# A change to a kernel

A Trainium2 kernel in raw Bass. Each change is traced through the code before it is run; then its result is given, and at the end why.

## The inputs

From the reference program:

~~~python
D_MODEL = 2048
BATCH = 1
SEQ = 256
DEPTH = 1
CHUNK = 64
PLE_DIM = 256
DN_HEADS = 16
DN_HEAD_DIM = 128
DN_WIDTH = DN_HEADS * DN_HEAD_DIM
SHORT_CONV = 4
CONV_CH = D_MODEL
CONV_KERNEL = 31
N_BRANCHES = 2
EPS = 1e-6
IN_SIZES = (3 * DN_WIDTH,
            DN_WIDTH,
            DN_HEADS,
            DN_HEADS,
            2 * CONV_CH,
            CONV_CH,
            N_BRANCHES * D_MODEL)
IN_COLS = sum(IN_SIZES)
N_HEADS = 16
QK_NOPE_DIM = 128
ROPE_DIM = 64
V_HEAD_DIM = 128
Q_LORA_RANK = 512
KV_LORA_RANK = 512
MLA_WIDTH = N_HEADS * V_HEAD_DIM
CONV_WIDTH = D_MODEL
CONV_K = 3
ROPE_THETA = 10000.0
RMS_EPS = 1e-6
BLOCK_Q = 128
IN_SPLIT = [
    Q_LORA_RANK,
    KV_LORA_RANK,
    ROPE_DIM,
    MLA_WIDTH,
    CONV_WIDTH,
    CONV_WIDTH,
    CONV_WIDTH,
    CONV_WIDTH,
    D_MODEL,
    D_MODEL,
]
IN_TOTAL = sum(IN_SPLIT)
_drawn_inputs = setup_inputs
def setup_inputs(seed=0):
    out = dict(first_inputs(seed))
    for name, value in second_inputs(seed + 1).items():
        if name != "x":
            out[name + "_2"] = value
    return out
def setup_inputs(seed=0):
    import zlib
    import numpy as np
    out = dict(_drawn_inputs(seed))
    spreads = {}
    factors = {'b_gate': 8.0,
     'b_dw': 2.892,
     'ln_b': 6.536,
     'pre_norm_g_2': 2.822,
     'q_a_norm_g_2': 8.0,
     'kv_a_norm_g_2': 8.0,
     'post_norm_g_2': 5.432}
    for name, (base, spread) in spreads.items():
        noise = np.random.default_rng([zlib.crc32(name.encode()), seed]).standard_normal(out[name].shape)
        drawn = base * np.exp(spread * noise) if base else spread * noise
        out[name] = __import__('jax').numpy.asarray(drawn.astype(out[name].dtype))
    for name, factor in factors.items():
        out[name] = (out[name] * factor).astype(out[name].dtype)
    return out
~~~

## The kernel

This version passes the check below. Parts that the changes do not touch are left out, as marked.

~~~python
from contextlib import ExitStack
import concourse.bass as bass
from concourse import mybir
ALU = mybir.AluOpType
ACT = mybir.ActivationFunctionType
AX = mybir.AxisListType
F32 = mybir.dt.float32
F32R = mybir.dt.float32r
I32 = mybir.dt.int32
P = 128
TOK = 256
TT = TOK // P
D = 2048
KT = D // P
NB = 512
NJ = D // NB
CT = NB // P
# ... lines 18 to 27 left out
HEADS, DK = 16, 128
SEQ_CHUNK = 64
GH = 4
TURNS = [h for m in range(GH // 2) for h in (m, m + GH // 2)]
TAPS = 31
LEVELS = 5
NCH = TOK // SEQ_CHUNK
SCAN = 2 * (NCH - 1)
CHUNK_ROWS = [slice(c * SEQ_CHUNK, (c + 1) * SEQ_CHUNK) for c in range(TOK // 2 // SEQ_CHUNK)]
SHORT = 4
# ... lines 38 to 65 left out
R_DW, R_BDW, R_LNG, R_LNB, R_GPRE, R_GPRE2, R_CW2, R_SC = 0, 31, 32, 33, 34, 35, 36, 40
N_ROWS = R_SC + 3 * SHORT
# ... lines 68 to 84 left out
ROW_SLOT = P // KT
SLOT_GAINS, SLOT_SC = R_LNG // ROW_SLOT, R_SC // ROW_SLOT
N_GAINS = R_CW2 + 3 - R_LNG
SLOTS = SLOT_SC + 2
AT_ROWS2 = N_ROWS % ROW_SLOT * KT
# ... lines 90 to 95 stand in the diff
LN_SILU, LN_GATE, LN_HI, LN_LO = (9, 15, 19, 23), (10, 16, 19, 24), (11, 17, 20, 25), (14, 18, 22, 26)
PARTS = 64 / D
class Phase:
    def __init__(self, k0, h0, b0, iters, halves, blocks):
        self.k0, self.h0, self.b0, self.iters = k0, h0, b0, iters
# ... lines 101 to 142 left out
class Chain:
    def __init__(self, eng, sem):
        self.eng, self.sem, self.n = eng, sem, 0
    def inc(self, ins):
        ins.then_inc(self.sem, 1)
        self.n += 1
    def wait(self, lag=0):
        if self.n > lag:
            self.eng.wait_ge(self.sem, self.n - lag)
    def link(self, ins):
        self.inc(ins)
        self.wait()
    def step(self):
        self.eng.sem_inc(self.sem, 1)
        self.n += 1
        self.wait()
# ... lines 159 to 163 left out
def build_layer(nc, t, out):
# ... lines 165 to 167 left out
    def sem(name):
        if name not in sems:
            sems[name] = ctx.enter_context(nc.semaphore(name))
        return sems[name]
# ... lines 172 to 189 left out
    with ctx:
# ... lines 191 to 195 left out
        lvl = sb("lvl", [P, LEVELS, SEQ_CHUNK])
        m1u = sb("m1u", [P, SEQ_CHUNK])
        tri_c, ident_c = sb("tri_c", [P, SEQ_CHUNK]), sb("ident_c", [P, SEQ_CHUNK])
        ones_mean = sb("ones_mean", [P, P])
        pc = sb("pc", [P, KT, N_ROWS])
# ... lines 201 to 256 left out
        with ExitStack() as st:
            s1 = lambda n, shape, dt=F32: sb(n, shape, dt, st)
            praw = s1("praw", [P, TT, NB])
            cpad = s1("cpad", [P, GH, SHORT - 1 + TOK])
            cy = s1("cy", [P, GH, TOK])
            cth = s1("cth", [P, TT, NB])
            qtok, qd = s1("qtok", [P, TT, GH, DK]), s1("qd", [P, TT, GH, DK])
            ktok, kb = s1("ktok", [P, TT, GH, DK]), s1("kb", [P, TT, GH, DK])
            kbe, ke = s1("kbe", [P, TT, GH, DK]), s1("ke", [P, TT, GH, DK])
            vb = s1("vb", [P, TT, GH, DK])
            sz = s1("sz", [P, TT, GH, DK])
            wq4 = s1("wq4", [P, 3, GH, SHORT])
# ... lines 269 to 274 left out
            decT, xs, bf, uinv, tinv = [s1(n, [P, TT, GH, SEQ_CHUNK]) for n in ("decT", "xs", "bf", "uinv", "tinv")]
            qkT = s1("qkT", [P, TT, GH, SEQ_CHUNK])
            state = s1("state", [P, GH, DK])
            oh, ol = s1("oh", [P, GH, TOK], F32R), s1("ol", [P, GH, TOK], F32R)
            gm, us, wT, otok, osq = xs, qd, kbT, qT, kT
        with ExitStack() as st:
            gy = sb("gy", [P, TT, D], F32, st)
# ... lines 282 to 330 left out
        acc_free = [sem("acc0_free"), sem("acc1_free")]
        def used(ph, hl, i=0):
# ... lines 333 to 424 left out
        def _(pool):
# ... lines 426 to 430 left out
            pool.sem_inc(sem("mask_ready"), 1)
            c.link(g.memset(neg_half[:], -0.5))
            def rsqrt(dst, src, scale, ready, value, post=None, half=None, square=None):
                pool.wait_ge(ready, value)
# ... lines 435 to 442 left out
                pool.sem_inc(sem("rstd_ready"), 1)
# ... lines 444 to 464 left out
            pool.sem_inc(sem("mask_ready"), 1)
# ... lines 466 to 483 left out
            c.wait()
            pool.sem_inc(sem("mask_ready"), 1)
            def bias(i):
                pool.dma_start(bgt[:, 0, :], t["b_gate"][0, bass.ds(i * NB, NB)].partition_broadcast(P)).then_inc(sem("bias_landed"), 16)
                pool.dma_start(bgt[:, 1, :], t["b_gate"][0, bass.ds(i * NB + D, NB)].partition_broadcast(P)).then_inc(sem("bias_landed"), 16)
# ... lines 489 to 520 left out
            def columns_k(i, first):
# ... lines 522 to 527 left out
                pool.sem_inc(sem("cols_ready"), 1)
            def delta_norm(d):
# ... lines 530 to 533 left out
                pool.sem_inc(sem("o_rstd"), 1)
            def delta_out(d):
                pool.wait_ge(sem("oT_lo"), 2 * (d + 1))
# ... lines 537 to 610 left out
            pool.sem_inc(sem("mask_ready"), 1)
            rsqrt(stat[:, 48:50], stat[:, 44:46], 1.0 / LORA, acc_free[0], freed(PH["QA"], 0))
            rsqrt(stat[:, 50:52], stat[:, 46:48], 1.0 / LORA, acc_free[1], freed(PH["KVA"], 0))
            pool.sem_inc(sem("ost_free"), 1)
            pool.sem_inc(sem("ct_free"), 1)
            c.restart()
            for i in range(NJ):
                pool.wait_ge(sem("ost_ready"), i + 1)
                c.step()
                pool.dma_start(o_dram[bass.ds(i, 1)].rearrange("a p n -> p (a n)"), ost[:].rearrange("p t h d -> p (t h d)")).then_inc(sem("o_out"), 16)
                pool.wait_ge(sem("o_out"), i * 16 + 16)
                pool.sem_inc(sem("ost_free"), 1)
                pool.wait_ge(sem("c_lo"), i + 1)
                c.step()
                for n, r in enumerate((r1h, r1l)):
                    pool.dma_start(cT_dram[n, bass.ds(i, 1)].rearrange("a p n -> p (a n)"),
                                   r[:, 2 * CT:3 * CT].rearrange("p a b -> p (a b)")).then_inc(sem("cT_out"), 16)
                pool.wait_ge(sem("cT_out"), i * 32 + 32)
                pool.sem_inc(sem("ct_free"), 1)
# ... lines 630 to 643 left out
        def _(act):
# ... lines 645 to 655 left out
            def sig(ins, name, value):
                ins.then_inc(sem(name), 1)
                act.wait_ge(sem(name), value)
# ... lines 659 to 667 left out
            def x_hi(m):
                stationary_hi(r1h, 2 * m, m % 4, [pc[:, 2 * m + q, R_GPRE:R_GPRE + 1] for q in range(2)],
# ... lines 670 to 679 left out
            def decays_softplus():
# ... lines 681 to 685 left out
                act.sem_inc(sem("table_ready"), 1)
            def decays_exp():
# ... lines 688 to 691 left out
                act.sem_inc(sem("table_ready"), 1)
            def decays_kend():
                act.wait_ge(sem("prep_ready"), PREP_KEND)
                c.link(A(kend[:], kend[:], ACT.Exp))
                act.sem_inc(sem("table_ready"), 1)
            def rope_sines():
# ... lines 698 to 700 left out
                act.sem_inc(sem("table_ready"), 1)
# ... lines 702 to 709 left out
            def upad_copy(i):
# ... lines 711 to 713 left out
                const = lambda a, r: pc[:, bass.ds(i * CT + a, 1), r:r + 1].rearrange("p a n -> p (a n)")
# ... lines 715 to 719 left out
            def gate_tanh(kind, tile, ph, bl, i, value):
                act.wait_ge(acc_free[kind], freed(ph, bl, i))
                sig(A(tile[:], tile[:], ACT.Tanh, scale=0.5), f"gate{kind}_ready", value)
# ... lines 723 to 795 left out
            def own(ph, hl, i, first):
                for n, (evac, _, pad, (_, conv_end), silu, back) in enumerate(OWN):
                    if hl == back + 1 and n < 2:
                        dst = (qtok, ktok)[n]
# ... lines 800 to 804 left out
                        sig(A(cy[:].rearrange("p h n -> p (h n)"), dst[:].rearrange("p t h d -> p (t h d)"), ACT.Square),
                            "qk_sq", i * 2 + (n + 1))
                for n, (evac, _, pad, (_, conv_end), silu, back) in enumerate(OWN):
# ... lines 808 to 813 left out
                    if hl == pad:
                        act.wait_ge(sem("ch_tr"), i * 3 + (n + 1))
                        act.wait_ge(sem("conv4_done"), i * 3 + (n + 1))
                        b = OWN_BANKS[n]
                        c.inc(nc.scalar.copy(cpad[:, 0:2, SHORT - 1:], X[:, b].rearrange("p (a b) -> p a b", a=2)))
                        sig(nc.scalar.copy(cpad[:, 2:4, SHORT - 1:], X[:, b + 1].rearrange("p (a b) -> p a b", a=2)),
                            "cpad_ready", i * 3 + (n + 1))
                    if hl == silu and n < 2:
                        act.wait_ge(sem("conv4_done"), i * 3 + (n + 2))
                        if n:
                            act.wait_ge(sem("tok_tr"), i * 2 + n)
                        sig(A(cth[:].rearrange("p t n -> p (t n)"), cy[:].rearrange("p h n -> p (h n)"), ACT.Tanh, scale=0.5),
# ... lines 826 to 832 stand in the diff
                        for h in range(GH):
                            ins = A(cy[:, h], cpad[:, h, 0:TOK], ACT.Copy, scale=wq4[:, n, h, 0:1])
                            if h < GH - 1:
                                c.inc(ins)
                        sig(ins, "tap0_ready", n + 1)
# ... lines 838 to 845 left out
            def delta(hl, dv):
                if hl == 1:
                    bank_copies(kT, (0, 1), "kT_tr", dv, "kT_ready")
                if hl == 2:
                    act.wait_ge(sem("decay_done"), dv(1, 1))
# ... lines 851 to 862 stand in the diff
                        ins = A(vb[:, x, h], X[:, 1, h * DK:(h + 1) * DK], ACT.Copy, scale=dcol[:, 6, x, h:h + 1])
                        if h < GH - 1:
                            c.inc(ins)
                    sig(ins, "vb_ready", dv(2, x + 1))
                if hl == 5:
                    act.wait_ge(sem("tinv_tr"), dv(1, 1))
                    sig(nc.scalar.copy(tinv[:].rearrange("p t h i -> p (t h i)"), X[:, 2]), "tinv_ready", dv(1, 1))
                if hl == 16:
                    bank_copies(us, (0, 1), "uw_done", dv, "uw_ready", 4)
                    for n, r in enumerate(CHUNK_ROWS):
                        act.wait_ge(sem("uw_done"), dv(4, TT + n + 1))
                        sig(nc.scalar.copy(wT[:, :, :, r].rearrange("p t h i -> p (t h) i"), X[:, 2 + n].rearrange("p (m i) -> p m i", i=SEQ_CHUNK)),
                            "uw_ready", dv(4, TT + n + 1))
                if hl in (18, 20, 22, 24):
# ... lines 877 to 879 left out
                    for h in (0, GH // 2):
                        ins = nc.scalar.copy(otok[rows, x, h:h + GH // 2].rearrange("p h d -> p (h d)"), X[out_rows[h], 1, h * DK:(h + GH // 2) * DK])
# ... lines 882 to 884 left out
                    c.wait()
# ... lines 886 to 895 left out
                if hl == 30:
                    act.wait_ge(sem("oT_tr"), dv(1, 1))
                    for q in range(2):
                        sig(A(oh[:, 2 * q:2 * q + 2], X[:, q].rearrange("p (a b) -> p a b", a=2), ACT.Copy, scale=pc2[:, R2_DN:R2_DN + 1]),
                            "oT_hi", dv(2, q + 1))
            ph = PH["QKVZ"]
            def ln_value(step):
# ... lines 903 to 907 left out
                for a in (2 * n % CT, 2 * n % CT + 1):
                    kt = CT * q + a
                    if n < 2:
                        ins = A(lnsq[:, a], y[:, kt], ACT.Identity, scale=pc[:, kt, R_LNG:R_LNG + 1], bias=pc[:, kt, R_LNB:R_LNB + 1])
# ... lines 912 to 959 left out
            def transposed_hi(banks, dst, tr, tr_value, name, value, scale):
                act.wait_ge(sem(tr), tr_value)
                for q in range(2):
                    sig(A(dst(q), X[:, banks[q]].rearrange("p (a b) -> p a b", a=2), ACT.Copy, scale=scale), name, value - 1 + q)
# ... lines 964 to 1002 left out
            def projected(n):
# ... lines 1004 to 1006 left out
                c.wait()
# ... lines 1008 to 1048 left out
            def first_hi(x):
# ... lines 1050 to 1053 left out
                for kt in range(CT):
                    cols = slice(x * P, (x + 1) * P)
                    ins = A(r2h[:, kt, cols], X[:, kt // 2, kt % 2 * TOK + x * P:kt % 2 * TOK + (x + 1) * P], ACT.Copy, scale=pc[:, kt, R_GPRE2:R_GPRE2 + 1])
# ... lines 1057 to 1195 left out
        def _(dve):
            c = Chain(dve, sem("dve_order"))
            V = nc.vector
            TC2 = TT * GH
            def sig(ins, name, value):
                ins.then_inc(sem(name), 1)
                dve.wait_ge(sem(name), value)
# ... lines 1203 to 1211 left out
            def over(ap, n):
                return ap.unsqueeze(2).to_broadcast([P, ap.shape[1], n])
            def rep(ap, n):
                return ap.unsqueeze(1).to_broadcast([P, n, ap.shape[1]])
            th = lambda tile: tile[:].rearrange("p t h d -> p (t h) d")
            col = lambda k: dcol[:, k].rearrange("p t h -> p (t h)")
            flat = lambda tile: tile[:].rearrange("p a b -> p (a b)")
            banks = lambda b: X[:, b:b + 2].rearrange("p b (h d) -> p (b h) d", h=GH)
            chunks = lambda b: X[:, b].rearrange("p (m d) -> p m d", d=SEQ_CHUNK)
            def gated(dst, tanh, s, done, free):
                dve.wait_ge(w_used, done)
                for x in range(TT):
                    V.scalar_tensor_tensor(dst(x), tanh(x), 1.0, acc[:, s, x], ALU.add, ALU.mult).then_inc(acc_free[s], 1)
                dve.wait_ge(acc_free[s], free)
            dve.sem_inc(lo_ready, LO_CREDIT)
            c.inc(V.memset(upad[:, :, 0:TAPS - 1], 0.0))
            c.wait()
            dve.sem_inc(sem("conv_done"), 1)
# ... lines 1230 to 1235 left out
            sig(V.tensor_tensor(stat[:, 0:2], stat[:, 40:42], stat[:, 42:44], ALU.add), "square_ready", SQ_X)
            dve.wait_ge(sem("rows_tr"), TR_GAINS)
            c.link(V.tensor_copy(pc[:, :, R_LNG:R_LNG + N_GAINS], X[:, 3, 0:N_GAINS * KT].rearrange("p (r k) -> p k r", k=KT)))
            dve.sem_inc(sem("prep_ready"), 1)
# ... lines 1240 to 1242 left out
            def rope_angles():
# ... lines 1244 to 1248 left out
                c.link(V.tensor_scalar(f(1), f(0), 1.0 / TWO_PI, MAGIC, ALU.mult, ALU.add))
                c.link(V.tensor_scalar(f(1), f(1), -MAGIC, None, ALU.add))
                c.link(V.scalar_tensor_tensor(f(2), f(1), -TWO_PI_1, f(0), ALU.mult, ALU.add))
                c.link(V.scalar_tensor_tensor(f(2), f(1), -TWO_PI_2, f(2), ALU.mult, ALU.add))
                c.link(V.scalar_tensor_tensor(f(2), f(1), -TWO_PI_3, f(2), ALU.mult, ALU.add))
                c.link(V.tensor_scalar(f(2), f(2), PI_BELOW, -PI_BELOW, ALU.min, ALU.max))
                dve.sem_inc(sem("prep_ready"), 1)
            def rope_cosines():
# ... lines 1257 to 1259 left out
                c.link(V.tensor_scalar(ct, ct, -2.0, 1.0, ALU.mult, ALU.add))
            def columns():
                dve.wait_ge(sem("rows_tr"), TR_ROWS)
                c.inc(V.tensor_copy(pc[:, :, 0:R_LNG], X[:, 0, 0:R_LNG * KT].rearrange("p (r k) -> p k r", k=KT)))
                c.inc(V.tensor_copy(pc[:, :, R_SC:N_ROWS], X[:, 1, 0:(N_ROWS - R_SC) * KT].rearrange("p (r k) -> p k r", k=KT)))
                c.link(V.tensor_copy(pc2[:], X[:, 1, (N_ROWS - R_SC) * KT:(N_ROWS - R_SC) * KT + N_ROWS2]))
                c.inc(V.tensor_scalar(pc[:, :, R_DW:R_DW + TAPS], pc[:, :, R_DW:R_DW + TAPS], 0.5, None, ALU.mult))
                c.inc(V.tensor_scalar(lnh[:], pc[:, :, R_LNG:R_LNG + 2], 0.5, None, ALU.mult))
                c.link(V.tensor_scalar(pc2[:, R2_DN:R2_DN + 1], pc2[:, R2_DN:R2_DN + 1], 0.5, None, ALU.mult))
                dve.sem_inc(sem("prep_ready"), 1)
            def stationary_lo(hi, lo, kt, src, gain, ready, value):
                dve.wait_ge(sem(ready), value)
# ... lines 1272 to 1277 left out
            def x_lo(m):
                sig(stationary_lo(r1h, r1l, 2 * m, X[:, m % 4], lambda kt: pc[:, kt, R_GPRE:R_GPRE + 1], "op_hi", 2 * OP_HT + m + 1), "op_lo", 2 * OP_HT + m + 1)
# ... lines 1280 to 1290 left out
            def decays_in():
# ... lines 1292 to 1296 left out
                c.link(V.tensor_tensor(a_in, ba[:, :, HEADS:2 * HEADS], rep(ba_const[:, 1, :], TT), ALU.add))
# ... lines 1298 to 1300 left out
                dve.sem_inc(sem("prep_ready"), 1)
            def decays_log():
                dve.wait_ge(sem("table_ready"), TABLE_SOFTPLUS)
                c.link(V.tensor_scalar(beta[:], ba_tmp[:, 0], 0.5, 0.5, ALU.mult, ALU.add))
                c.inc(V.tensor_scalar(hbeta[:], beta[:], 0.5, None, ALU.mult))
                c.link(V.tensor_tensor(ba_tmp[:, 5], ba_tmp[:, 5], ba_tmp[:, 4], ALU.add))
                c.link(V.scalar_tensor_tensor(glog[:], ba_tmp[:, 5], -1.0, rep(ba_const[:, 0, :], TT), ALU.mult, ALU.mult))
                dve.sem_inc(sem("prep_ready"), 1)
            def decays_end():
# ... lines 1310 to 1314 left out
                dve.sem_inc(sem("prep_ready"), 1)
            def glu(ph, bl, i, sg_free, value):
                dve.wait_ge(acc_free[0], sg_free)
                if value is not None:
                    dve.wait_ge(sem("uT_tr"), value)
                gated(lambda x: u[:, x], lambda x: sg[:, x], 1, used(ph, 8 * bl + 7, i), freed(ph, bl, i))
            def gate_bias(kind, ph, bl, i, value):
                dve.wait_ge(sem("bias_landed"), 32 * value)
                dve.wait_ge(w_used, used(ph, 8 * bl + 7, i))
                for x in range(TT):
                    V.tensor_tensor((gtA, gtB)[kind][:, x], acc[:, kind, x], bgt[:, kind, :], ALU.add).then_inc(acc_free[kind], 1)
            def tap(k, cur, src, w, out):
                c.wait(tap.apart - 1)
                win = src[..., k:k + TOK]
                c.inc(V.scalar_tensor_tensor(out if k == TAPS - 1 else cur, win, w[:, k:k + 1], cur, ALU.mult, ALU.add))
            def conv_steps(steps, slot, first, last):
                n, m = len(steps), last - first + 1
                if first <= slot <= last:
                    for k, a, i in steps[n * (slot - first) // m:n * (slot - first + 1) // m]:
                        tap(k, ycur[:, a], upad[:, a], pcw[:, a, :], y[:, bass.ds(i * CT + a, 1)].rearrange("p a n -> p (a n)"))
# ... lines 1335 to 1357 left out
            with dve.Fori(0, ph.iters) as i:
                steps = [(k, a, i) for k in range(1, TAPS) for a in range(CT)]
                tap.apart = CT
                for hl in range(ph.hn):
                    ahead(ph, hl, i)
                    if hl == 0:
                        c.link(V.tensor_copy(pcw[:], pc[:, bass.ds(i * CT, CT), 0:TAPS + 1]))
# ... lines 1365 to 1370 left out
                    conv_steps(steps, hl, 4, 31)
                c.wait()
                dve.sem_inc(sem("conv_done"), 1)
# ... lines 1374 to 1376 left out
            LAST = NJ - 1
            steps = [(k, a, LAST) for k in range(1, TAPS) for a in range(CT)]
            tap.apart = CT
            for hl in range(ph.hn):
                ahead(ph, hl)
                if hl == 0:
                    c.link(V.tensor_copy(pcw[:], pc[:, LAST * CT:, 0:TAPS + 1]))
# ... lines 1384 to 1390 left out
                conv_steps(steps, hl, 4, 44)
# ... lines 1392 to 1397 left out
            row4 = rep(rows[:], CT)
# ... lines 1399 to 1405 left out
            for hl in range(ph.hn):
# ... lines 1407 to 1409 left out
                conv_steps(steps, 16 + hl, 4, 44)
                if 16 + hl == 44:
                    c.wait()
                    dve.sem_inc(sem("conv_done"), 1)
                if hl == LN_MEAN + 2:
# ... lines 1415 to 1443 stand in the diff
                    if hl == back + 2 and n < 2:
# ... lines 1445 to 1468 stand in the diff
                if hl == 3:
                    dve.wait_ge(sem("B_done"), dv(1, 1))
                    dve.wait_ge(sem("decT_ready"), dv(1, 1))
                    sig(V.tensor_tensor(th(bf), chunks(2), th(decT), ALU.mult), "bf_ready", dv(1, 1))
                    c.inc(V.tensor_tensor(th(decT), th(decT), rep(tri_c[:], TC2), ALU.mult))
                    c.link(V.tensor_tensor(th(xs), th(bf), rep(m1u[:], TC2), ALU.mult))
                    sig(V.tensor_tensor(th(uinv), rep(ident_c[:], TC2), th(xs), ALU.subtract), "uinv_ready", dv(1, 1))
                if hl == 4:
                    dve.wait_ge(sem("qdT_tr"), dv(1, 1))
                    sig(V.tensor_copy(th(qdT), banks(2)), "qdT_ready", dv(1, 1))
                if hl == 5:
                    dve.wait_ge(sem("qk_done"), dv(1, 1))
                    sig(V.tensor_tensor(th(qkT), chunks(0), th(decT), ALU.mult), "qkT_ready", dv(1, 1))
                def v_silu(x):
                    dve.wait_ge(sem("cth_ready"), dv(3, 3))
                    at = slice(x * P, (x + 1) * P)
                    v = flat(cth).rearrange("p (h n) -> p h n", h=GH)[:, :, at]
                    sig(V.scalar_tensor_tensor(v, v, 1.0, cy[:, :, at], ALU.add, ALU.mult), "v_ready", dv(2, x + 1))
                for l in range(LEVELS):
                    if hl == 6 + 2 * l:
                        dve.wait_ge(sem("lx_done"), dv(LEVELS, l + 1))
                        sig(V.tensor_tensor(th(xs), chunks(0), rep(lvl[:, l, :], TC2), ALU.mult), "xs_ready", dv(LEVELS, l + 1))
                    if hl == 7 + 2 * l:
                        dve.wait_ge(sem("ly_done"), dv(LEVELS, l + 1))
                        s = 4 << l
                        late = lambda ap: ap.rearrange("p m (b s) -> p (m b) s", s=s)[:, :, s // 2:]
                        early = lambda ap: ap.rearrange("p m (b s) -> p (m b) s", s=s)[:, :, 0:s // 2]
                        ins = V.tensor_tensor(late(th(uinv)), late(th(uinv)), late(chunks(0)), ALU.subtract)
                        if l < LEVELS - 1:
                            c.inc(ins)
# ... lines 1499 to 1506 stand in the diff
                        dve.wait_ge(sem("scan_done"), dv(SCAN, 2 * n))
                        for h in (0, GH // 2):
                            v = us[rows, x, h:h + GH // 2].rearrange("p h d -> p (h d)")
                            ins = V.tensor_tensor(v, v, X[out_rows[h], 0, h * DK:(h + GH // 2) * DK], ALU.subtract)
                            if h == 0:
                                c.inc(ins)
                        sig(ins, "scan_ready", dv(SCAN, 2 * n))
                        c.wait()
                    if hl == 18 + 2 * n and n < NCH - 1:
# ... lines 1516 to 1518 left out
                        else:
                            for h in range(GH):
                                ins = V.scalar_tensor_tensor(state[:, h], state[:, h], degl[:, x, n % 2, h:h + 1],
                                                             X[:, 0, h * DK:(h + 1) * DK], ALU.mult, ALU.add)
                                if h < GH - 1:
                                    c.inc(ins)
                            sig(ins, "scan_ready", dv(SCAN, 2 * n + 1))
                            c.wait()
                if hl == 25:
                    dve.wait_ge(sem("o_sq"), dv(2, 1))
                    sig(V.tensor_reduce(col(11), th(osq), AX.X, ALU.add), "o_square", dv(1, 1))
# ... lines 1530 to 1536 stand in the diff
                                                   oh[:, 2 * q:2 * q + 2].bitcast(F32), ALU.mult, ALU.subtract), "oT_lo", dv(2, q + 1))
            dve.wait_ge(sem("gate_out"), 32 * NJ)
            dve.wait_ge(sem("mask_ready"), MASK_LVL)
            c.link(V.memset(cpad[:, :, 0:SHORT - 1], 0.0))
            dve.sem_inc(sem("conv4_done"), 1)
            for hl in range(ph.hn):
# ... lines 1543 to 1553 left out
                if hl == 4:
# ... lines 1555 to 1557 left out
                    c.wait()
                    dve.sem_inc(sem("once_ready"), 1)
                if hl in LN_NORM:
                    ln_norm(LN_NORM.index(hl))
                if hl in LN_SILU:
                    q = LN_SILU.index(hl)
                    dve.wait_ge(sem("ln_value"), 2 * CT * (q + 1))
                    sig(V.scalar_tensor_tensor(q4(y, q), lnt[:], 1.0, lnsq[:], ALU.add, ALU.mult), "ln_silu", q + 1)
# ... lines 1566 to 1584 left out
            def branch_b(j):
                dve.wait_ge(sem(f"tile_landed{j % 2}"), 16 * (j // 2 + 1))
                gated(lambda x: gy[:, x, j * NB:(j + 1) * NB], lambda x: gth[j % 2][:, x].rearrange("p h d -> p (h d)"),
                      j % 2, used(ph, 8 * j + 7), freed(ph, j))
                dve.sem_inc(sem("gy_ready"), 1)
# ... lines 1590 to 1597 stand in the diff
                gated(lambda x: mtmp[:, x], lambda x: gth[j % 2][:, x].rearrange("p h d -> p (h d)"), j % 2,
                      used(PH["YA"], 8 * j + 7), freed(PH["YA"], j))
                sig(V.tensor_tensor(mtmp, mtmp, gy[:, :, j * NB:(j + 1) * NB], ALU.add), "m_ready", OP_M + j + 1)
            def merged_lo(hi, lo, j, base):
                for q in range(2):
# ... lines 1603 to 1616 left out
            def mix_gain(j):
                js = slice(j * NB, (j + 1) * NB)
                dve.wait_ge(acc_free[j % 2], freed(PH["MIX"], j))
                c.link(V.tensor_tensor(mix[:, :, js], mix[:, :, js], rep(gpost[:, js], TT), ALU.mult))
# ... lines 1621 to 1633 left out
            sig(V.tensor_reduce(stat[:, 4:6], squares(16), AX.X, ALU.add), "square_ready", SQ_MIX)
# ... lines 1635 to 1639 left out
            def residual(j):
                js = slice(j * NB, (j + 1) * NB)
                dve.wait_ge(sem(f"tile_landed{j % 2}"), 64 + 16 * (j // 2 + 1))
                c.inc(V.scalar_tensor_tensor(mix[:, 0, js], mix[:, 0, js], stat[:, 6:7], xres[:, j % 2, 0], ALU.mult, ALU.add))
                sig(V.scalar_tensor_tensor(mix[:, 1, js], mix[:, 1, js], stat[:, 7:8], xres[:, j % 2, 1], ALU.mult, ALU.add), "op_ready", j + 1)
# ... lines 1645 to 1657 left out
            def ple(j):
                js = slice(j * NB, (j + 1) * NB)
                dve.wait_ge(sem("tanh_ready"), TANH_PLE + j + 1)
                for x in range(TT):
                    V.scalar_tensor_tensor(e[:, x, js], pth[:, x], 1.0, e[:, x, js], ALU.add, ALU.mult).then_inc(acc_free[j % 2], 1)
                dve.wait_ge(acc_free[j % 2], freed(ph, j))
                dve.sem_inc(sem("ple_gated"), 1)
            gained = lambda j: e[:, :, j * NB:(j + 1) * NB] if j < NJ - 1 else xres[:, 0]
            def ple_gain(j):
                js = slice(j * NB, (j + 1) * NB)
                c.link(V.tensor_tensor(gained(j), e[:, :, js], rep(gple[:, js], TT), ALU.mult))
# ... lines 1669 to 1681 left out
            def ple_last(x):
# ... lines 1683 to 1686 left out
                V.scalar_tensor_tensor(e[:, x, last], pth[:, x], 1.0, e[:, x, last], ALU.add, ALU.mult).then_inc(acc_free[1], 1)
                dve.wait_ge(acc_free[1], freed(ph, NJ - 1) - (TT - 1) + x)
                dve.sem_inc(sem("tile0_dve") if x == 0 else sem("ple_gated"), 1)
            def last_gain(x):
                c.link(V.tensor_tensor(xres[:, 0, x], e[:, x, last], gple[:, last], ALU.mult))
            def row_sum(x):
                dve.wait_ge(sem("row_sq"), ROWS_PLE - TT + x + 1)
                sig(V.tensor_reduce(stat[:, 8 + x:9 + x], squares(24)[:, x:x + 1], AX.X, ALU.add), "square_ready", SQ_PLE + x)
            def x2_part(x, j):
                js = slice(j * NB, (j + 1) * NB)
                return V.scalar_tensor_tensor(mix[:, x, js], gained(j)[:, x], stat[:, 10 + x:11 + x], mix[:, x, js], ALU.mult, ALU.add)
# ... lines 1698 to 1700 left out
            def first_lo(x):
                for kt in range(CT):
# ... lines 1703 to 1708 left out
                    ins = V.scalar_tensor_tensor(r2l[:, kt, cols], X[:, kt // 2, kt % 2 * TOK + x * P:kt % 2 * TOK + (x + 1) * P],
                                                 pc[:, kt, R_GPRE2:R_GPRE2 + 1], r2h[:, kt, cols].bitcast(F32), ALU.mult, ALU.subtract)
# ... lines 1711 to 1716 left out
            def h2_lo(j):
                lo_block(r2h, r2l, j, lambda kt: pc[:, kt, R_GPRE2:R_GPRE2 + 1], OP_H2)
# ... lines 1719 to 1734 left out
            def rope(x1, x2, dst, cos, sin, t1, t2):
# ... lines 1736 to 1740 left out
                c.link(V.tensor_tensor(dst[..., ROPE // 2:], t1, t2, ALU.add))
            def scaled(tile, at, rstd_value, value):
                dve.wait_ge(sem("rstd_ready"), rstd_value)
                c.inc(V.tensor_scalar(tile[:, 0], tile[:, 0], stat[:, at:at + 1], None, ALU.mult))
                sig(V.tensor_scalar(tile[:, 1], tile[:, 1], stat[:, at + 1:at + 2], None, ALU.mult), "op_ready", OP_LAT - OP_X1 + value)
            gain = lambda kt: pc2[:, kt:kt + 1]
            for hl in range(PH["QA"].hn):
# ... lines 1748 to 1754 left out
                if hl == 7:
                    dve.wait_ge(sem("row_sq"), ROWS_PLE + TT * NJ)
                    sig(V.tensor_reduce(stat[:, 12:14], squares(32), AX.X, ALU.add), "square_ready", SQ_X2)
# ... lines 1758 to 1782 left out
            def conv_branch(i):
                dve.wait_ge(sem("bz_tr"), i + 1)
                c.wait()
# ... lines 1786 to 1788 left out
                dve.sem_inc(sem("c_ready"), 1)
# ... lines 1790 to 1792 left out
            for i in range(ph.iters):
                for hl in range(ph.hn):
# ... lines 1795 to 1805 left out
                    if hl == 5:
# ... lines 1807 to 1811 left out
                        dve.sem_inc(sem("qr_ready"), 1)
# ... lines 1813 to 1835 left out
                    if hl in (27, 28):
                        dve.wait_ge(sem("u2_ready"), i + 1)
                        steps = [(k, a) for k in range(TAPS2) for a in range(CT)]
                        for k, a in steps[6 * (hl - 27):6 * (hl - 26)]:
                            c.wait(CT - 1)
                            win, w = u2pad[:, a, k:k + TOK], wc2[:, a, k:k + 1]
# ... lines 1842 to 1896 left out
            def out_gain(j):
                js = slice(j * NB, (j + 1) * NB)
                dve.wait_ge(acc_free[j % 2], freed(PH["OUT"], j))
                c.link(V.tensor_tensor(outst[:, :, js], outst[:, :, js], rep(gpost2[:, js], TT), ALU.mult))
# ... lines 1901 to 1909 left out
            def last_gain(x):
                js = slice((NJ - 1) * NB, NJ * NB)
                dve.wait_ge(acc_free[1], freed(ph, NJ - 1) - (TT - 1) + x)
                sig(V.tensor_reduce(stat[:, 60 + x:61 + x], squares(52)[:, x:x + 1], AX.X, ALU.add), "square_ready", SQ_OUT + x)
                c.link(V.tensor_tensor(outst[:, x, js], outst[:, x, js], gpost2[:, js], ALU.mult))
            def finished(x, j):
                js = slice(j * NB, (j + 1) * NB)
                sig(V.scalar_tensor_tensor(outst[:, x, js], outst[:, x, js], stat[:, 62 + x:63 + x], x2r[:, x, js], ALU.mult, ALU.add),
# ... lines 1918 to 1930 left out
        def _(pe):
# ... lines 1932 to 1985 left out
            pe.sem_inc(w_used, HL)
# ... lines 1987 to 2052 left out
            def part_sums(tile, kt):
                r = CHUNK_ROWS[kt % 2]
                return T.matmul(X[r, 0, 0:TOK], ones_mean[:, 0:SEQ_CHUNK], tile, start=kt < 2, stop=kt >= KT - 2)
# ... lines 2056 to 2071 left out
            def own(ph, hl, i):
                for n, (_, to_channels, _, _, _, back) in enumerate(OWN):
# ... lines 2074 to 2078 left out
                    if hl == back and n < 2:
                        pe.wait_ge(sem("s_ready"), i * 2 + (n + 1))
                        pf = cth[:].rearrange("p a b -> p (a b)")
                        for x in range(TT):
                            for h in range(GH):
                                ins = T.transpose(X[:, 2 + x, h * DK:(h + 1) * DK], pf[:, h * TOK + x * P:h * TOK + (x + 1) * P], ident[:])
                        ins.then_inc(sem("tok_tr"), 1)
            PAIRS = [(x, h) for x in range(TT) for h in range(GH)]
            def per_chunk(bank, lhsT, rhs):
                for m, (x, h) in enumerate(PAIRS):
                    for r in CHUNK_ROWS:
                        ins = T.matmul(X[r, bank, m * SEQ_CHUNK:(m + 1) * SEQ_CHUNK], lhsT(x, h, r), rhs(x, h, r), start=True, stop=True)
# ... lines 2091 to 2095 left out
            def per_head_tr(bank, src, name=None):
                for x, h in PAIRS:
                    ins = T.transpose(X[:, bank + x, h * P:(h + 1) * P], src[:, x, h], ident[:])
                    if name is not None and h == GH - 1:
                        ins.then_inc(sem(name), 1)
# ... lines 2101 to 2106 stand in the diff
                    per_head_tr(2, kb).then_inc(sem("kbT_tr"), 1)
                if hl == 1:
                    pe.wait_ge(sem("kT_ready"), dv(2, 2))
                    pe.wait_ge(sem("gm_ready"), dv(1, 1))
                    T.matmul(X[:, 0], strict_lo[:], gm[:].rearrange("p t h i -> p (t h i)"), start=True, stop=True).then_inc(sem("decay_done"), 1)
# ... lines 2112 to 2114 left out
                if hl == 3:
                    pe.wait_ge(sem("decT_ready"), dv(1, 1))
                    pe.wait_ge(sem("q_scaled"), dv(1, 1))
                    per_head_tr(0, qtok, "qT_tr")
                    pe.wait_ge(sem("bf_ready"), dv(1, 1))
                    per_head_tr(2, qd).then_inc(sem("qdT_tr"), 1)
# ... lines 2121 to 2126 left out
                for l in range(LEVELS):
# ... lines 2128 to 2134 left out
                    if hl == 6 + 2 * l:
                        pe.wait_ge(sem("xs_ready"), dv(LEVELS, l + 1))
                        ins = per_chunk(0, rows_of(xs), rows_of(uinv))
                        if l < LEVELS - 1:
                            if hl == 10 and i is not None:
# ... lines 2140 to 2147 stand in the diff
                    for h in range(GH):
                        at = h * TOK + x * P
                        ins = T.transpose(X[:, 1, h * DK:(h + 1) * DK], cth[:].rearrange("p a b -> p (a b)")[:, at:at + P], ident[:])
                    ins.then_inc(sem("v_tr"), 1)
                if hl == 15:
# ... lines 2153 to 2160 left out
                    for m, (x, h) in enumerate(PAIRS):
                        for n, r in enumerate(CHUNK_ROWS):
                            ins = T.matmul(X[:, 2 + n, m * SEQ_CHUNK:(m + 1) * SEQ_CHUNK], kbe[r, x, h], uinv[r, x, h], start=True, stop=True)
                            if (x, h) == PAIRS[-1]:
                                ins.then_inc(sem("uw_done"), 1)
                for n in range(NCH):
                    x, (rows, out_rows) = n // 2, scan_rows(n)
                    hs = [slice(h * DK, (h + 1) * DK) for h in range(GH)]
# ... lines 2169 to 2457 left out
~~~

## The check

Each version is built for the chip and then run in the instruction-level simulator with its race detector on. The run must end, and the outputs must be finite and agree with the reference within bounds. A version can fail by a data race, a semaphore race, a deadlock, NaN or inf, wrong values, a read of memory that it has not written, or a refusal by the build. The simulator fills memory that was never written with NaN and refuses most reads of bytes that still belong to an earlier tile.

## Change 1, to the kernel above

~~~diff
--- before.py
+++ after.py
@@ -90,6 +90,7 @@
 R2_QA, R2_KV, R2_DN, N_ROWS2 = 0, 4, 8, 9
 OWN = ((8, 9, 10, (11, 14), 15, 16), (16, 18, 19, (20, 22), 23, 24), (24, 25, 26, (27, 29), 30, 31))
 OWN_BANKS = (2, 2, 0)
+V_CONV = (4, 8)
 LN_MEAN = 29
 LN_NORM = (5, 6, 7, 8)
 LN_VALUE = (6, 6, 7, 8, 9, 10, 11, 12, 16, 16, 17, 18, 19, 20, 21, 22)
@@ -826,7 +827,7 @@
                             "cth_ready", i * 3 + (n + 1))
             def first_taps(hl):
                 for n, (_, _, _, (conv, _), _, _) in enumerate(OWN):
-                    if hl == conv - 1:
+                    if hl == conv - 1 and n < 2:
                         act.wait_ge(sem("once_ready"), ONCE_TAPS)
                         if n:
                             act.wait_ge(sem("qk_square"), n)
@@ -851,12 +852,12 @@
                     sig(A(decT[:].rearrange("p t h i -> p (t h i)"), X[:, 0], ACT.Exp), "decT_ready", dv(1, 1))
                 if hl == 4:
                     bank_copies(qT, (0, 1), "qT_tr", dv, "qT_ready")
-                if hl == 4:
+                if hl == 9:
                     act.wait_ge(sem("conv4_done"), dv(3, 4))
                     sig(A(cth[:].rearrange("p t n -> p (t n)"), cy[:].rearrange("p h n -> p (h n)"), ACT.Tanh, scale=0.5),
                         "cth_ready", dv(3, 3))
-                if hl in (8, 10):
-                    x = (hl - 8) // 2
+                if hl in (12, 14):
+                    x = (hl - 12) // 2
                     act.wait_ge(sem("v_tr"), dv(2, x + 1))
                     act.wait_ge(sem("cols_ready"), dv(1, 1))
                     for h in range(GH):
@@ -1415,29 +1416,33 @@
                     ln_centered(0)
             c.restart()
             ph = PH["QKVZ"]
+            def short_conv(hl, n, conv, conv_end, value, tap0):
+                if hl == conv:
+                    dve.wait_ge(sem("cpad_ready"), value)
+                    if tap0:
+                        dve.wait_ge(sem("tap0_ready"), n + 1)
+                steps, m = [(k, h) for k in range(tap0, SHORT) for h in range(GH)], conv_end - conv + 1
+                for k, h in steps[len(steps) * (hl - conv) // m:len(steps) * (hl - conv + 1) // m]:
+                    c.wait(GH - 1)
+                    win, w = cpad[:, h, k:k + TOK], wq4[:, n, h, k:k + 1]
+                    if k == 0:
+                        c.inc(V.tensor_scalar(cy[:, h], win, w, None, ALU.mult))
+                    else:
+                        c.inc(V.scalar_tensor_tensor(cy[:, h], win, w, cy[:, h], ALU.mult, ALU.add))
+                if hl == conv_end:
+                    c.wait()
+                    dve.sem_inc(sem("conv4_done"), 1)
             def own(ph, hl, i, tap0=0):
+                if hl == 26:
+                    c.link(V.tensor_copy(wq4[:, 2], pc[:, bass.ds(i * GH, GH), R_SC + 2:N_ROWS:3]))
                 if hl == 0:
-                    for n in range(3):
+                    for n in range(2):
                         c.link(V.tensor_copy(wq4[:, n], pc[:, bass.ds(i * GH, GH), R_SC + n:N_ROWS:3]))
                     if tap0:
                         dve.sem_inc(sem("once_ready"), 1)
                 for n, (_, _, _, (conv, conv_end), silu, back) in enumerate(OWN):
-                    if hl == conv:
-                        dve.wait_ge(sem("cpad_ready"), i * 3 + (n + 1))
-                        if tap0:
-                            dve.wait_ge(sem("tap0_ready"), n + 1)
-                    if conv <= hl <= conv_end:
-                        steps, m = [(k, h) for k in range(tap0, SHORT) for h in range(GH)], conv_end - conv + 1
-                        for k, h in steps[len(steps) * (hl - conv) // m:len(steps) * (hl - conv + 1) // m]:
-                            c.wait(GH - 1)
-                            win, w = cpad[:, h, k:k + TOK], wq4[:, n, h, k:k + 1]
-                            if k == 0:
-                                c.inc(V.tensor_scalar(cy[:, h], win, w, None, ALU.mult))
-                            else:
-                                c.inc(V.scalar_tensor_tensor(cy[:, h], win, w, cy[:, h], ALU.mult, ALU.add))
-                    if hl == conv_end:
-                        c.wait()
-                        dve.sem_inc(sem("conv4_done"), 1)
+                    if conv <= hl <= conv_end and n < 2:
+                        short_conv(hl, n, conv, conv_end, i * 3 + (n + 1), tap0)
                     if hl == silu and n < 2:
                         dve.wait_ge(sem("cth_ready"), i * 3 + (n + 1))
                         sig(V.scalar_tensor_tensor(flat(cth), flat(cth), 1.0, flat(cy), ALU.add, ALU.mult), "s_ready", i * 2 + (n + 1))
@@ -1445,24 +1450,26 @@
                         dve.wait_ge(sem("qk_sq"), i * 2 + (n + 1))
                         sig(V.tensor_reduce(col(8 + n), cy[:].rearrange("p a n -> p (a n)").rearrange("p (m d) -> p m d", d=DK), AX.X, ALU.add),
                             "qk_square", i * 2 + (n + 1))
-                if hl == 31:
+                if hl == 29:
                     dve.wait_ge(sem("cols_ready"), i + 1)
                     sig(V.tensor_tensor(th(ktok), th(ktok), over(col(2), DK), ALU.mult), "ktok_ready", i + 1)
                     sig(V.tensor_tensor(th(kb), th(ktok), over(col(3), DK), ALU.mult), "kb_ready", i + 1)
+                if hl == 31:
+                    sig(V.tensor_tensor(th(gm), rep(tri_c[:], TC2), over(col(7), SEQ_CHUNK), ALU.mult), "gm_ready", i + 1)
+                    c.link(V.tensor_tensor(th(qtok), th(qtok), over(col(0), DK), ALU.mult))
             def z_silu(ph, i):
                 dve.wait_ge(sem("tanh_ready"), i + (TANH_Z + 1))
                 gated(lambda x: sz[:, x].rearrange("p h d -> p (h d)"), lambda x: sz[:, x].rearrange("p h d -> p (h d)"), 1, used(ph, 31, i), freed(ph, 3, i))
             def delta(hl, dv):
                 if hl == 0:
-                    sig(V.tensor_tensor(th(gm), rep(tri_c[:], TC2), over(col(7), SEQ_CHUNK), ALU.mult), "gm_ready", dv(1, 1))
+                    sig(V.tensor_tensor(th(qd), th(qtok), over(col(1), DK), ALU.mult), "q_scaled", dv(1, 1))
                 if hl == 2:
-                    c.link(V.tensor_tensor(th(qtok), th(qtok), over(col(0), DK), ALU.mult))
-                    sig(V.tensor_tensor(th(qd), th(qtok), over(col(1), DK), ALU.mult), "q_scaled", dv(1, 1))
-                if hl == 8:
                     c.inc(V.tensor_tensor(th(kbe), th(ktok), over(col(4), DK), ALU.mult))
-                if hl == 10:
+                if hl == 2:
                     sig(V.tensor_tensor(th(ke), th(ktok), over(col(5), DK), ALU.mult), "k_scaled", dv(1, 1))
                     c.wait()
+                if V_CONV[0] <= hl <= V_CONV[1]:
+                    short_conv(hl, 2, *V_CONV, dv(3, 3), 0)
                 if hl == 1:
                     dve.wait_ge(sem("kbT_tr"), dv(1, 1))
                     sig(V.tensor_copy(th(kbT), banks(2)), "kbT_ready", dv(1, 1))
@@ -1499,8 +1506,8 @@
                             ins = V.tensor_tensor(early(th(tinv)), early(th(tinv)), early(chunks(2)), ALU.subtract)
                         sig(ins, "inv_ready", dv(LEVELS, l + 1))
                         c.wait()
-                if hl in (6, 7):
-                    v_silu(hl - 6)
+                if hl in (10, 11):
+                    v_silu(hl - 10)
                 for n in range(NCH):
                     x, (rows, out_rows) = n // 2, scan_rows(n)
                     if hl == 17 + 2 * n and n:
@@ -1530,7 +1537,7 @@
                 if hl == 28:
                     dve.wait_ge(sem("o_sq"), dv(2, 2))
                     sig(V.tensor_tensor(th(otok), th(otok), th(sz), ALU.mult), "o_gated", dv(1, 1))
-                if hl == 31:
+                if hl == 30:
                     for q in range(2):
                         dve.wait_ge(sem("oT_hi"), dv(2, q + 1))
                         sig(V.scalar_tensor_tensor(ol[:, 2 * q:2 * q + 2], X[:, q].rearrange("p (a b) -> p a b", a=2), pc2[:, R2_DN:R2_DN + 1],
@@ -1590,8 +1597,8 @@
             for hl in range(ph.hn):
                 ahead(ph, hl)
                 delta(hl, dv)
-                if hl and hl % 8 == 0:
-                    branch_b(hl // 8 - 1)
+                if hl in (12, 16, 24):
+                    branch_b((hl - 8) // 8)
             branch_b(NJ - 1)
             def merge(j):
                 dve.wait_ge(sem(f"tile_landed{j % 2}"), 16 * (j // 2) + 48)
@@ -2101,6 +2108,9 @@
                 return ins
             def delta(hl, dv, i=None):
                 if hl == 0:
+                    if dv(2, 0):
+                        pe.wait_ge(sem("oT_hi"), dv(2, 0))
+                        pe.wait_ge(sem("oT_lo"), dv(2, 0))
                     pe.wait_ge(sem("ktok_ready"), dv(1, 1))
                     per_head_tr(0, ktok, "kT_tr")
                     pe.wait_ge(sem("kb_ready"), dv(1, 1))
@@ -2140,8 +2150,8 @@
                                 pe.wait_ge(sem("cpad_ready"), i * 3 + 1)
                             ins = per_chunk(2, rows_of(uinv), rows_of(xs))
                         ins.then_inc(sem("ly_done"), 1)
-                if hl in (7, 9):
-                    x = (hl - 7) // 2
+                if hl in (11, 13):
+                    x = (hl - 11) // 2
                     pe.wait_ge(sem("v_ready"), dv(2, x + 1))
                     if x:
                         pe.wait_ge(sem("vb_ready"), dv(2, x))
~~~

### Trace

1. Hunks in order.
 - `V_CONV = (4, 8)`: new constant.
 - ACT `first_taps`: n = 2 is dropped, so one `tap0_ready` increment goes.
 - ACT `delta`: the v tanh on `cth` moves from hl 4 to 9; the `vb` copies from PSUM bank 1 move from 8, 10 to 12, 14.
 - DVE `short_conv` and `own`: the v convolution leaves `own` (27 to 29) for `delta` (4 to 8). `wq4[:, 2]` is loaded at hl 26. `ktok` and `kb` scaling moves from 31 to 29; `gm` and the `qtok` scaling move into hl 31.
 - DVE `delta`: `qd` at hl 0, `kbe` and `ke` at hl 2.
 - `v_silu` moves to 10, 11; `ol` moves from 31 to 30.
 - `branch_b` moves to hl 12, 16, 24.
 - PE `delta`: hl 0 gains waits on `oT_hi` and `oT_lo`; the v transposes move to 11, 13.

2. Does removing n = 2 from `first_taps` strand a wait? On DVE, `tap0_ready` is awaited only under `if tap0:`, with n + 1 = 1 or 2. The delta call is `short_conv(hl, 2, *V_CONV, dv(3, 3), 0)`, so its tap0 is 0 and it waits only on `cpad_ready`. ACT still gives 1 and 2. Nothing is stranded.

3. Does the moved convolution cover all its steps? There are 4 taps × 4 heads = 16 steps in 5 slots, with bounds 0, 3, 6, 9, 12, 16. Step k on head h follows step k − 1 on that head by four increments, and `c.wait(GH - 1)` leaves at most three open. Other `c.inc` calls in between only make that wait stronger. Tap 0 uses `tensor_scalar` and writes `cy` before it is accumulated. Complete.

4. `wq4[:, 2]`: is it written before use? `own` at hl 26 links the copy for group i, and the reader is delta hl 4 of the next trip. The previous group's convolution ended with `c.wait()` at hl 8, before hl 26. The slice `R_SC + 2:N_ROWS:3` is the old one with n = 2. In the first trip ACT no longer reads that third, so `once_ready` after two copies suffices.

5. Semaphore values of the v path. `conv4_done` starts at 1, from the memset. The convolutions for q and k in group 0 bring it to 3, and v in delta brings it to 4 = dv(3, 4) for d = 0. At trip i = 1, ACT waits at hl 9 for 4, and at hl 10 `cpad` for q waits for i * 3 + 1 = 4. So ACT cannot overwrite `cpad` while the v taps read it. `cth_ready` then goes to 3 at hl 9, and to 4 at hl 15 for q of group 1. For the last group (3), delta asks `conv4_done` 13 and `cth_ready` 12. The orders agree.

6. Can these waits form a cycle near hl 10? PE at hl 10 waits for `xs_ready` (DVE hl 10) and `cpad_ready` i * 3 + 1 (ACT hl 10). ACT at hl 10 needs `ch_tr` (PE hl 9) and `conv4_done` (DVE hl 8). DVE at hl 10 gives `xs_ready` before `v_silu(0)`, which needs ACT hl 9. DVE at hl 11 needs `ly_done` from PE hl 10. PE hl 11 needs DVE hl 10; ACT hl 12 needs PE hl 11; PE hl 13 needs `vb_ready` from ACT hl 12 and `v_ready` from DVE hl 11. Every edge goes back, so there is no cycle.

7. `cy` at hl 11: `v_silu(1)` reads `cy[:, :, 128:256]`, and the q convolution, `OWN[0]` = (11, 14), overwrites all of `cy` with tap 0 at the same hl. Which comes first on DVE, `own` or `delta`? The loop body that calls both is left out. The earlier code gives evidence: `ktok_ready` was raised in `own` at hl 31 and `ol` read PSUM banks 0, 1 in `delta` at hl 31, while PE hl 0 overwrote banks 0, 1 after waiting for `ktok_ready` before its first transpose. That wait protects the banks only if DVE runs `delta` before `own`. With that order `sig` in `v_silu(1)` finishes before tap 0. The printed lines favour safety without showing the call order.

8. `cth`: ACT writes it at hl 9. Its last reader was PE `tok_tr` for k at hl 24, a transpose that ACT's `ktok` copy consumes at about hl 25. After `v_silu`, PE reads it at 11 and 13; ACT overwrites it at hl 15, after waiting for `v_tr` dv(2, 2) at hl 14. `v_silu(1)` touches columns 128 to 255 of each head and the first transposes read 0 to 127. Ordered.

9. PSUM bank 1: transposes at 11 and 13, ACT reads at 12 and 14. The second transpose waits for `vb_ready` of the first. The level products at these slots use banks 0 and 2, and the q channel transposes banks 2 and 3. The Trainium skill's PSUM page says collisions are per bank and quadrant, so no sharing arises here. The hl 15 waits are left out, but the product with `vb` is fed by ACT's `vb` at 12 and 14.

10. `ktok_ready` now comes at hl 29, before `ol` at hl 30. What keeps PE's hl 0 transposes off banks 0, 1? The added `pe.wait_ge(sem("oT_hi"), dv(2, 0))` and the `oT_lo` wait close it. For the group after the first the value is 2, the count two increments per group give. For a register expression, `if dv(2, 0):` is taken if it is truthy, and a value of 0 then passes at once; how such an expression answers a truth test is not printed. DVE hl 30 needs ACT hl 30, which needs `oT_tr`, all before PE's next hl 0.

11. Aliases: `gm` is `xs`. At `own` hl 31 the last `xs` readers, PE's level 4 products, are behind DVE's `ly_done` wait at hl 15. `us` is `qd`: `qd` is written at hl 0, after `o_gated` at hl 28 waited for `o_sq`, which follows the last scan output. `qtok` is linked at hl 31 before `qd` reads it. `kbe` and `ke` at hl 2 have readers at hl 15 and in the scan of the same group; the earlier group's scan has ended.

12. Pool: DVE now waits for `cols_ready` at hl 29, while `delta_out` waits for `oT_lo` from hl 30. Pool issuing `delta_out` ahead of `columns_k` would close a cycle. The call order is left out; `columns_k` needs `qk_square` from hl 26, so nothing printed puts it after. `col(0)` and `col(7)` are covered by the wait at hl 29, as the old code read them after that same wait.

13. `branch_b`: (12 − 8) // 8 = 0, then 1, 2, and the closing call gives 3. Block 2 reuses acc slot 0 from PE hl 16, and slot 0 is freed at DVE hl 12, whose predecessors need PE only up to hl 11. No stall.

14. Weighing: no printed line breaks. The riskiest new access is the `cy` read of `v_silu(1)` at hl 11 beside tap 0 of q, closed by `sig` in `v_silu` given the delta-first order that the old `ktok_ready` guard implies. The unseen Pool order is the remaining doubt. The forecast is a pass.

Verdict before the run: it passes the check (chance of passing: 79 in 100).

### Result

The version passed the check. It also gave the right result on a Trainium2 chip.

## Why change 1 passed

A near version failed with a data race:

~~~text
RaceCondition: Single-core race (core 0)
WRITE(gy) without proper synchronization with prior op READ(cy) which is Activation instruction #650, but this WRITE is only synchronized with Activation instructions through #648.
Prior Instruction I-2740 : ACT Activation wait:S[conv4_done]>=13 out=[dt.float32@cth_set:[[1024, 128], [1, 1024]]] in=[dt.float32@cy_set:[[1024, 128], [1, 1024]], 0, 0.5, 0] func=ActivationFunctionType.Tanh  update:S[cth_ready]++1
[cut]
~~~

From that version to this one:

~~~diff
--- before.py
+++ after.py
@@ -1598,6 +1598,6 @@
                 ahead(ph, hl)
                 delta(hl, dv)
-                if hl and hl % 8 == 0:
-                    branch_b(hl // 8 - 1)
+                if hl in (12, 16, 24):
+                    branch_b((hl - 8) // 8)
             branch_b(NJ - 1)
             def merge(j):
~~~

The risk is memory reuse. `gy` is allocated in a second `ExitStack` after the one holding `cy` closes, and the near version's message shows the two sharing bytes. In the code, `branch_b(j)` writes `gy[:, x, j * NB:(j + 1) * NB]` from the last group's delta on; in the near version DVE had not waited for ACT's v tanh over `cy` when `branch_b(0)` came.

The change moves that tanh from `hl == 4` to `hl == 9`. In the near version `branch_b(0)` stayed at hl 8, from `hl % 8 == 0`. Its write was ordered only after Activation #648, but #650 is the Tanh reading `cy`, with `S[conv4_done]>=13` = 3 * 3 + 4: the last group. The printed part of the message does not name the writing instruction, but the lines that differ move only the `branch_b(0)` call, so it is DVE's `gated` there.

`if hl in (12, 16, 24):` cures it. DVE reaches `v_silu(0)` at hl 10 first, which waits for `cth_ready` dv(3, 3), the tanh's own increment; `sig` then also completes both `v_silu` reads of `cy`. In the old kernel `v_silu` at hl 6 and 7 gave the same protection to hl 8. The rule, that a write into reused bytes must be ordered after every engine's last read, comes from the message.

The trace in hindsight. The forecast was right, but the deciding risk was not reached. Step 13 tests `branch_b` only for block numbers and a PE stall; step 11 lists aliases without `gy` over `cy`. Step 14 named `v_silu(1)` beside tap 0 as riskiest, while the near version raced on `gy` against the v tanh. The useful fact, `cth_ready` 12 following `conv4_done` 13, stood in step 5 unused for this. No step states a falsehood. Steps 7, 10 and 12 leaned on an unseen call order or the unprinted truth test in `if dv(2, 0):`; the passing run settles these in the simulator, and the chip gave the right result.

To carry over. When a read of a buffer is moved later, find every tensor allocated over its bytes in a later scope, and check that the writes to those bytes are still ordered after the moved read.
